# A change to a kernel

A Trainium2 kernel in raw Bass. Each change is traced through the code before it is run; then its result is given, and at the end why.

## The inputs

From the reference program:

~~~python
D_MODEL = 1024
BATCH = 1
SEQ = 512
DEPTH = 2
DEC_BATCH = 8
DEC_SEQ = 8
PAST_LEN = 4096
PAGE_SIZE = 128
N_MIXERS = 2
N_A_LAYERS = (DEPTH + 1) // 2
N_B_LAYERS = DEPTH // 2
HEAD_SIZE = 64
RWKV_HEADS = D_MODEL // HEAD_SIZE
DECAY_LORA = 64
AAA_LORA = 64
GATE_LORA = 128
GN_EPS = 6.4e-4
CONV_WIDTH = 31
LN_EPS = 1e-5
N_KEYS = 128
N_EXPERTS = N_KEYS * N_KEYS
PEER_HEADS = 8
PEER_TOPK = 16
PEER_DQ = 256
PEER_DK_HALF = PEER_DQ // 2
PEER_BLOCK = 128
RMS_EPS = 1e-6
kernel_name = "rwkv7_conformerconv_peer_hybrid_step"
_drawn_inputs = setup_inputs
def setup_inputs(seed: int = 0) -> dict:
    key = jax.random.key(seed)
    ks = iter(jax.random.split(key, 64))
    f32 = jnp.float32
    nrm = lambda shape, scale: jax.random.normal(next(ks), shape, f32) * scale
    D, A, Bn = D_MODEL, N_A_LAYERS, N_B_LAYERS
    H, N = RWKV_HEADS, HEAD_SIZE
    return {
        "x_prompt": nrm((BATCH, SEQ, D), 1.0),
        "x_sample": nrm((DEC_BATCH, DEC_SEQ, D), 1.0),
        "state_wkv": nrm((A, DEC_BATCH, H, N, N), 0.5),
        "state_shift": nrm((A, DEC_BATCH, D), 1.0),
        "state_conv": nrm((Bn, DEC_BATCH, CONV_WIDTH - 1, D), 0.5),
        "rwkv_mu": jax.random.uniform(next(ks), (A, 6, D), f32),
        "rwkv_w_rkv": nrm((A, 3, D, D), D ** -0.5),
        "rwkv_w0": nrm((A, D), 0.5) - 1.0,
        "rwkv_w1": nrm((A, D, DECAY_LORA), D ** -0.5),
        "rwkv_w2": nrm((A, DECAY_LORA, D), 0.5 * DECAY_LORA ** -0.5),
        "rwkv_a0": nrm((A, D), 0.1),
        "rwkv_a1": nrm((A, D, AAA_LORA), D ** -0.5),
        "rwkv_a2": nrm((A, AAA_LORA, D), 0.5 * AAA_LORA ** -0.5),
        "rwkv_g1": nrm((A, D, GATE_LORA), D ** -0.5),
        "rwkv_g2": nrm((A, GATE_LORA, D), GATE_LORA ** -0.5),
        "rwkv_k_k": 0.85 + nrm((A, D), 0.05),
        "rwkv_k_a": 1.0 + nrm((A, D), 0.05),
        "rwkv_r_k": nrm((A, H, N), 0.1),
        "rwkv_ln_w": 1.0 + nrm((A, D), 0.05),
        "rwkv_ln_b": nrm((A, D), 0.01),
        "rwkv_w_o": nrm((A, D, D), D ** -0.5),
        "conv_w_pw1": nrm((Bn, D, 2 * D), D ** -0.5),
        "conv_b_pw1": nrm((Bn, 2 * D), 0.01),
        "conv_w_dw": nrm((Bn, CONV_WIDTH, D), CONV_WIDTH ** -0.5),
        "conv_b_dw": nrm((Bn, D), 0.01),
        "conv_ln_g": 1.0 + nrm((Bn, D), 0.05),
        "conv_ln_b": nrm((Bn, D), 0.01),
        "conv_w_pw2": nrm((Bn, D, D), D ** -0.5),
        "conv_b_pw2": nrm((Bn, D), 0.01),
        "norm_mix": 1.0 + nrm((DEPTH, D), 0.05),
        "norm_ffn": 1.0 + nrm((DEPTH, D), 0.05),
        "peer_w_q": nrm((DEPTH, D, PEER_HEADS * PEER_DQ), D ** -0.5),
        "peer_sub_keys": nrm((DEPTH, PEER_HEADS, 2, N_KEYS, PEER_DK_HALF), PEER_DK_HALF ** -0.5),
        "peer_u": nrm((DEPTH, N_EXPERTS, D), D ** -0.5),
        "peer_v": nrm((DEPTH, N_EXPERTS, D), PEER_HEADS ** -0.5),
        "norm_final": 1.0 + nrm((D,), 0.05),
    }
def setup_inputs(seed=0):
    import zlib
    import numpy as np
    out = dict(_drawn_inputs(seed))
    spreads = {}
    factors = {'rwkv_ln_b': 2.774,
     'conv_b_pw1': 4.516,
     'conv_b_dw': 3.308,
     'conv_ln_b': 4.989,
     'conv_b_pw2': 3.636}
    for name, (base, spread) in spreads.items():
        noise = np.random.default_rng([zlib.crc32(name.encode()), seed]).standard_normal(out[name].shape)
        drawn = base * np.exp(spread * noise) if base else spread * noise
        out[name] = __import__('jax').numpy.asarray(drawn.astype(out[name].dtype))
    for name, factor in factors.items():
        out[name] = (out[name] * factor).astype(out[name].dtype)
    return out
~~~

## The kernel

This version passes the check below. Parts that the changes do not touch are left out, as marked.

~~~python
import concourse.bass as bass
from concourse import mybir
from contextlib import ExitStack
import numpy as np
F32 = mybir.dt.float32
U32 = mybir.dt.uint32
ALU = mybir.AluOpType
ACT = mybir.ActivationFunctionType
AX = mybir.AxisListType
P = 128
D = 1024
C = D // P
T = 512
SB, ST = 8, 8
NS = SB * ST
N = T + NS
HALF = N // 2
NB = T // P
HD = 64
TAPS = 31
PAST = TAPS - 1
HEADS, TOPK, NKEYS = 8, 16, 128
# ... lines 23 to 30 left out
NPAR = TAP0 + TAPS
class Steps:
    def __init__(self, sem, names, start=0, a_pass_ahead=False):
        self.sem, self.names, self.next = sem, list(names), 0
        self.start = len(self.names) if a_pass_ahead else start
    def value(self, name, i=0):
        return i * len(self.names) + (self.start + self.names.index(name) + 1)
    def all_before(self, i):
        return i * len(self.names) + self.start
    def before(self, name, i):
        assert self.start == len(self.names)
        return i * len(self.names) + (self.names.index(name) + 1)
    def begin(self, engine):
        assert self.start and self.next == 0
        engine.sem_inc(self.sem, self.start)
    def at(self, name):
        assert self.names[self.next] == name, (name, self.names[self.next])
        self.next = (self.next + 1) % len(self.names)
        return self.sem
class Region:
    def __init__(self, tensor, at=0):
        self.tensor, self.at = tensor, at
    def cut(self, *shape, parts=P, dtype=F32):
        n = int(np.prod(shape))
        view = self.tensor[0:parts, self.at:self.at + n]
        self.at += n
        assert self.at <= self.tensor.shape[1], (self.at, self.tensor.shape)
        if dtype != F32:
            view = view.bitcast(dtype)
        if len(shape) == 2:
            view = view.rearrange("p (a b) -> p a b", b=shape[1])
        if len(shape) == 3:
            view = view.rearrange("p (a b c) -> p a b c", b=shape[1], c=shape[2])
        return view
def halves(view):
    return view.rearrange("p (a b) -> p a b", b=HALF)
def of_banks(psum, bank, parts=slice(0, P)):
# ... lines 68 to 70 left out
def rmsnorm(nc, K, gain, out, store=None, ahead=()):
    n = K.name()
    x_in, constants = K.x_in, K.constants
    act_s = Steps(K.sem(f"{n}_act"), [f"square{c}" for c in range(C)] + ["root"])
    pe_s = Steps(K.sem(f"{n}_pe"), [f"summed{c}" for c in range(C)])
    dve_s = Steps(K.sem(f"{n}_dve"), [f"scaled{c}" for c in range(C)])
# ... lines 77 to 79 left out
    with nc.Block() as block:
        @block.scalar
        def _(act):
# ... lines 83 to 89 left out
            act.activation(halves(root), of_banks(K.ps, 0), ACT.Sqrt,
                                      bias=K.eps[:, 0:1], scale=1.0 / D).then_inc(act_s.at("root"), 1)
# ... lines 92 to 101 left out
        def _(dve):
# ... lines 103 to 106 left out
            for c in range(C):
                dve.scalar_tensor_tensor(out=out[:, c, :], in0=K.x[:, c, :],
                                                    scalar=K.par[:, gain, c:c + 1], in1=inv,
                                                    op0=ALU.mult, op1=ALU.mult).then_inc(dve_s.at(f"scaled{c}"), 1)
        @block.sync
        def _(sp):
            for buffer, source, loaded in ahead:
                sp.dma_start(buffer, source).then_inc(loaded, 16)
            if store is not None:
                for c in range(C):
                    sp.wait_ge(dve_s.sem, dve_s.value(f"scaled{c}"))
# ... lines 118 to 120 left out
    K.x_in, K.constants, K.level_in = [K.sem(f"x_in{j}") for j in range(C // 2)], K.sem("constants_loaded"), K.sem("level_in")
# ... lines 122 to 132 left out
def wkv(nc, K, I, normed, low_in, xm, y_out, hid_wa, hid_g, R, xm_at, wo_done, x_back, low2, prm, low_loaded, prm_loaded, wl):
# ... lines 134 to 138 left out
    at, rt, bt, kt = (factors[:, j, :] for j in range(4))
# ... lines 140 to 155 left out
    assert Q0.at <= dead_at + 3 * N
# ... lines 157 to 160 left out
    g_s = in_turn([Q3.cut(N) for _ in range(2)], Z.cut(N))
    bon = in_turn([Q3.cut(N) for _ in range(2)], Z.cut(N))
    y_s = Q3.cut(T)
    sc_state, s_tmp = [Q3.cut(P) for _ in range(2)], Q3.cut(P)
    r_tok, u_tok = Q3.cut(P), Q3.cut(P)
    yc, ysq = ([one] * (C - 1) + [Z.cut(T)] for one in (Q3.cut(T), Q3.cut(T)))
# ... lines 167 to 181 stand in the diff
        names = [f"{x}.0" for x in front.split()]
        for i in range(C):
            for x in steps:
                n = i + x.startswith("+") - x.startswith("-")
                if 0 <= n < C:
                    names.append(f"{x.lstrip('+-')}.{n}")
        return names + [f"{x[1:]}.{C - 1}" for x in steps if x.startswith("-")]
    pe_s = Steps(K.sem("wkv_pe"), passes("wa0 wa1 n1 n0 g",
                 ["bonus"] + [f"gram_{x}{e}" for x in ("L", "LT", "G", "RB", "RK") for e in range(2)]
                 + [x for l in range(1, LEVELS) for x in (f"y{l}_0", f"y{l}_1",
                                                         {1: "tok_v", 2: "tok_b", 3: "tok_k", LEVELS - 1: "+k0"}.get(l),
                                                         f"dXT{l}_0", f"dXT{l}_1") if x]
                 + "R0 +wa0 +wa1 U0 Y0 S0 R1 +k1 U1 Y1 S1 +r0 R2 U2 Y2 S2 +r1 +n1 +n0 R3 U3 +v0 Y3 S3 mean +v1 +g var".split()))
    act_s = Steps(K.sem("wkv_act"), passes("k0 k1 w0 a0 w1 a1 r0 r1 n1 n0 exps v0 v1 g",
                  ["gram_L0", "gram_L1"]
                  + [x for l in range(1, LEVELS) for x in (f"y{l}_0", f"y{l}_1",
                                                          {1: "tok_v", 2: "tok_b", 3: "tok_k"}.get(l)) if x]
                  + "+k0 R0 +w0 +a0 +w1 +a1 U0 R1 U1 +k1 +exps +r0 R2 U2 +r1 +n1 +n0 R3 U3 +v0 Y +v1 ysq +g sd".split()))
    dve_s = Steps(K.sem("wkv_dve"), passes("logs kf kk rk factors",
# ... lines 201 to 205 left out
    pool_s = Steps(K.sem("wkv_pool"), passes("", ["s_factors", "s_copies"]
                   + [f"co{l}_{e}" for l in range(1, LEVELS - 1) for e in range(2)] + ["XT_sides"]))
    assert NB == 4 and SLEVELS == 3
    ps = K.ps
    Y_AT, D_AT = P, 2 * P
    lev = lambda l, t: K.level[:, 2 * l + t, :]
    of_head = lambda e: slice(HD * e, HD * e + HD)
    of_half = lambda h: slice(h * HALF, (h + 1) * HALF)
# ... lines 214 to 227 left out
        tt, n = dve.tensor_tensor, (at.stop - at.start) // 4
# ... lines 229 to 252 left out
    with nc.Block() as block:
        @block.sync
        def _(sp):
# ... lines 256 to 258 left out
            for i in range(C):
                if i < C - 1:
                    for j, name in enumerate(("k1", "r1", "v1")):
                        if i:
                            sp.wait_ge(pe_s.sem, pe_s.value(f"{name}.{i}"))
                        else:
                            sp.wait_ge(mix_pe.sem, mix_pe.value(("key", "receptance", "value")[j]))
# ... lines 266 to 281 left out
            for j, t in enumerate((slice(0, T // 2), slice(T // 2, N))):
# ... lines 283 to 286 left out
        def _(pe):
            def project(n, src, j, h, name, bank):
                for k in range(C):
                    last = pe.matmul(ps[:, bank, 0:HALF], K.w[j][:, k, :], src[:, k, of_half(h)], start=k == 0, stop=k == C - 1)
# ... lines 291 to 293 left out
            def norm_sums(n, h):
                pe.matmul(ps[:, N_BANK[h] if n else 2 + h, 0:HALF], K.headones, sq[:, of_half(h)], start=True, stop=True).then_inc(pe_s.at(f"n{h}.{n}"), 1)
            def decay_and_rate(n, h):
                w_bank, a_bank = WA_BANK[h] if n else (2, 3)
                pe.matmul(ps[:, w_bank, 0:HALF], low2[0:HD, 0, :], hid_wa[0:HD, of_half(h)], start=True, stop=True)
                pe.matmul(ps[:, a_bank, 0:HALF], low2[HD:P, 0, :], hid_wa[HD:P, of_half(h)], start=True,
                          stop=True).then_inc(pe_s.at(f"wa{h}.{n}"), 1)
            def mixed(name, w, src, bank, k):
                pe.wait_ge(mix_dve.sem, mix_dve.value(f"{name}{k}"))
                for s in range(2):
                    last = pe.matmul(ps[:, bank + s, 0:HALF], w[:, k, :], src[:, k, of_half(s)], start=k == 0, stop=k == C - 1)
                if k == C - 1:
# ... lines 306 to 320 stand in the diff
                pe.wait_ge(low_loaded, 16)
                pe.wait_ge(mix_act.sem, mix_act.value("rate"))
                decay_and_rate(0, 0)
                for k in range(3, 6):
                    mixed("receptance", K.w[1], xm[0], 6, k)
                pe.wait_ge(act_s.sem, act_s.value("a0.0"))
                decay_and_rate(0, 1)
                for k in range(6, C):
                    mixed("receptance", K.w[1], xm[0], 6, k)
# ... lines 330 to 334 left out
                for k in range(C):
                    mixed("gate", low[:, :, P:2 * P], normed, 4, k)
                pe.wait_ge(mix_act.sem, mix_act.value("gate"))
# ... lines 338 to 362 left out
            def small_gram(i, name, left, right, bank, tiles):
                for b in range(NB):
                    for j, left_half, right_half, at_col in tiles:
                        for e in range(2):
                            col = slice(at_col + b * HD, at_col + (b + 1) * HD)
# ... lines 368 to 537 left out
        def _(act):
            def decay_and_rate(n, h):
                act.wait_ge(pe_s.sem, pe_s.value(f"wa{h}.{n}"))
                w_bank, a_bank = WA_BANK[h] if n else (2, 3)
                act.activation(sg[:, of_half(h)], ps[:, w_bank, 0:HALF], ACT.Sigmoid, bias=prm[:, W0:W0 + 1]).then_inc(act_s.at(f"w{h}.{n}"), 1)
                act.activation(av[:, of_half(h)], ps[:, a_bank, 0:HALF], ACT.Sigmoid, bias=prm[:, A0:A0 + 1]).then_inc(act_s.at(f"a{h}.{n}"), 1)
            def key(n, h):
                if n:
                    act.wait_ge(pe_s.sem, pe_s.value(f"k{h}.{n}"))
                else:
                    act.wait_ge(mix_pe.sem, mix_pe.value("key"))
                got = ps[:, K_BANK[h] if n else 4 + h, 0:HALF]
                act.activation(k_s[:, of_half(h)], got, ACT.Copy)
                act.activation(sq[:, of_half(h)], got, ACT.Square, scale=prm[:, K_K:K_K + 1]).then_inc(act_s.at(f"k{h}.{n}"), 1)
            def receptance(n, h):
                if n:
                    act.wait_ge(pe_s.sem, pe_s.value(f"r{h}.{n}"))
                else:
                    act.wait_ge(mix_pe.sem, mix_pe.value("receptance"))
                act.activation(r_s[:, of_half(h)], ps[:, R_BANK[h] if n else 6 + h, 0:HALF], ACT.Copy).then_inc(act_s.at(f"r{h}.{n}"), 1)
            def key_norm(n, h):
                act.wait_ge(pe_s.sem, pe_s.value(f"n{h}.{n}"))
                act.activation(nrm[:, of_half(h)], ps[:, N_BANK[h] if n else 2 + h, 0:HALF], ACT.Sqrt).then_inc(act_s.at(f"n{h}.{n}"), 1)
            def value(n, h):
                if n:
                    act.wait_ge(pe_s.sem, pe_s.value(f"v{h}.{n}"))
                    act.wait_ge(pool_s.sem, pool_s.value(f"s_copies.{n - 1}"))
                else:
                    act.wait_ge(mix_pe.sem, mix_pe.value("value"))
                act.activation(v_s[:, of_half(h)], ps[:, V_BANK[h] if n else h, 0:HALF], ACT.Copy).then_inc(act_s.at(f"v{h}.{n}"), 1)
            def exps(n, part):
                if part == 0:
                    act.wait_ge(dve_s.sem, dve_s.value(f"logs.{n}"))
                    act.activation(e_pos, cum, ACT.Exp, scale=-KAPPA)
                if part == 1:
                    act.activation(e_neg, cum, ACT.Exp, scale=KAPPA)
# ... lines 574 to 583 stand in the diff
            for j in range(2):
                key(0, j)
            for j in range(2):
                decay_and_rate(0, j)
            for j in range(2):
                receptance(0, j)
            key_norm(0, 1)
            key_norm(0, 0)
            for part in range(3):
                exps(0, part)
            for j in range(2):
                value(0, j)
            act.wait_ge(mix_pe.sem, mix_pe.value("gate"))
            act.activation(halves(hid_g), of_banks(ps, 4), ACT.Sigmoid).then_inc(mix_act.at("gate"), 1)
            def gate_terms(n):
                act.wait_ge(pe_s.sem, pe_s.value(f"g.{n}"))
                act.activation(halves(g_s[n]), of_banks(ps, 4), ACT.Copy).then_inc(act_s.at(f"g.{n}"), 1)
            def keep_sums(j):
                act.wait_ge(wo_summed, j + 1)
                act.activation(wo_part[:, 2 * j:2 * j + 2, :], in_two(ps[:, 4 + j, :]), ACT.Copy).then_inc(wo_kept, 1)
            gate_terms(0)
            for i in range(C):
                n, more = i + 1, i < C - 1
                for e, bank in enumerate((6, 7)):
                    act.wait_ge(pe_s.sem, pe_s.value(f"gram_L{e}.{i}"))
                    act.activation(L[:, e], by_block(ps[:, bank, 0:NB * HD]), ACT.Copy)
                    act.activation(L_low[HD:P, e], by_block(ps[HD:P, bank, NB * HD:2 * NB * HD]), ACT.Copy).then_inc(act_s.at(f"gram_L{e}.{i}"), 1)
                for l in range(1, LEVELS):
                    for g in range(2):
                        act.wait_ge(pe_s.sem, pe_s.value(f"y{l}_{g}.{i}"))
                        f = slice(0, P + HD if l < LEVELS - 1 else 2 * P)
                        act.activation(XY[g][:, :, f], ps[:, 4 * g:4 * g + 2, f], ACT.Copy).then_inc(act_s.at(f"y{l}_{g}.{i}"), 1)
                    if l <= 3:
                        j, bank, name = ((2, 6, "tok_v"), (0, 7, "tok_b"), (1, 6, "tok_k"))[l - 1]
                        act.wait_ge(pe_s.sem, pe_s.value(f"{name}.{i}"))
                        act.activation(ptok[:, j], by_block(ps[:, bank, :]), ACT.Copy).then_inc(act_s.at(f"{name}.{i}"), 1)
                def rows_R(b):
                    act.wait_ge(pe_s.sem, pe_s.value(f"R{b}.{i}"))
                    act.activation(r_tok, ps[:, 0, 0:P], ACT.Copy).then_inc(act_s.at(f"R{b}.{i}"), 1)
                def rows_U(b):
                    act.wait_ge(pe_s.sem, pe_s.value(f"U{b}.{i}"))
                    act.activation(u_tok, ps[:, 0, P:2 * P], ACT.Copy).then_inc(act_s.at(f"U{b}.{i}"), 1)
# ... lines 626 to 655 left out
                act.activation(y_s, ps[:, 1, :], ACT.Copy).then_inc(act_s.at(f"Y.{i}"), 1)
# ... lines 657 to 667 left out
                act.activation(in_two(sd[i]), ps[:, 0:2, 0:T // 2], ACT.Sqrt, bias=K.eps[:, 1:2], scale=1.0 / HD).then_inc(act_s.at(f"sd.{i}"), 1)
        @block.vector
        def _(dve):
            tt, ts, stt = dve.tensor_tensor, dve.tensor_scalar, dve.scalar_tensor_tensor
            def neighbours():
                dve.wait_ge(low_in, 32)
                hs, xs = (v[:, :, T:N].rearrange("p c (b t) -> p c b t", t=ST) for v in (normed, xx))
                tt(xx[:, :, 1:T], normed[:, :, 0:T - 1], normed[:, :, 1:T], ALU.subtract)
# ... lines 676 to 682 stand in the diff
            def logs(n):
                dve.wait_ge(prm_loaded, n * 16 + 16)
                dve.tensor_copy(ln[:, n % 2], prm[:, LN_W:LN_W + 2])
                dve.wait_ge(act_s.sem, act_s.value(f"w1.{n}"))
# ... lines 687 to 689 left out
                seqs = cum[:, T:N].rearrange("p (b t) -> p b t", t=ST)
                dve.tensor_copy(sc[:, 0:NB], blocks[:, :, P // 2 - 1])
                dve.tensor_copy(sc[:, NB:2 * NB], blocks[:, :, P - 1])
                dve.tensor_copy(sc[:, 3 * NB:3 * NB + SB], seqs[:, :, ST - 1])
                dve.drain()
                tt(sc[:, 2 * NB:3 * NB], sc[:, NB:2 * NB], sc[:, 0:NB], ALU.subtract)
                tt(blocks, blocks, unsq(sc[:, 0:NB], 2, P), ALU.subtract)
                dve.drain()
                tt(lprev, cum, sg, ALU.subtract).then_inc(dve_s.at(f"logs.{n}"), 1)
            def rated_key(n):
                dve.wait_ge(act_s.sem, act_s.value(f"{'k1' if n else 'a1'}.{n}"))
                ts(kf, av, 1.0, prm[:, K_A:K_A + 1], ALU.subtract, ALU.mult)
                dve.drain()
                stt(out=kf, in0=kf, scalar=1.0, in1=k_s, op0=ALU.add, op1=ALU.mult).then_inc(dve_s.at(f"kf.{n}"), 1)
            def reciprocal(view, part):
                w = view.shape[-1] // 4
                dve.reciprocal(view[:, part * w:(part + 1) * w], view[:, part * w:(part + 1) * w])
# ... lines 707 to 725 left out
                tt(bt, ba, e_neg, ALU.mult)
                dve.memset(sc_state[0], 0.0).then_inc(dve_s.at(f"factors.{n}"), 1)
            def last_norm(i):
# ... lines 729 to 738 stand in the diff
            for k in range(C):
                mix(2, xm[2][:, k, :], k).then_inc(mix_dve.at(f"value{k}"), 1)
            logs(0)
            rated_key(0)
            dve.wait_ge(rows_ready, 1)
            for k in range(C):
                mix(5, normed[:, k, :], k).then_inc(mix_dve.at(f"gate{k}"), 1)
            norm_floor(0)
            for part in range(4):
                reciprocal(nrm, part)
# ... lines 749 to 754 left out
            for i in range(C):
# ... lines 756 to 774 left out
                for l in range(1, LEVELS):
                    for g in range(2):
                        dve.wait_ge(pe_s.sem, pe_s.value(f"dXT{l}_{g}.{i}"))
                        if l < LEVELS - 1:
                            rows = later(XTd[:, :, 2 * g:2 * g + 2].rearrange("p e b f -> p e (b f)"), l)
                            tt(rows, rows, packed(ps[:, 4 * g:4 * g + 2, D_AT:D_AT + HD], l), ALU.add).then_inc(dve_s.at(f"XT{l}_{g}.{i}"), 1)
# ... lines 781 to 824 left out
        def _(pool):
            pool.memset(XT, 0.0).then_inc(zeroed, 1)
            pool.wait_ge(K.level_in, 16)
            for i in range(C):
                pool.wait_ge(dve_s.sem, dve_s.value(f"factors.{i}"))
                if i == 0:
                    pool.wait_ge(mix_pe.sem, mix_pe.value("gate"))
# ... lines 832 to 845 left out
                pool.tensor_copy(K.keep[:, i, 5, :], bon[i][:, T:N]).then_inc(pool_s.at(f"s_copies.{i}"), 1)
# ... lines 847 to 865 left out
def retrieval_and_conv(nc, K, I, wo_done, wo_part, x_back, last_norm_of_half):
    RING, DIAGS, LEAD, COLS = 11, 8, 2, 12
# ... lines 868 to 874 left out
    PASSES = [(p, head) for p in range(4) for head in range(HEADS)]
# ... lines 876 to 880 left out
    R = Region(K.arena)
# ... lines 882 to 888 left out
    q_sb, s_sb = R.cut(2, 3 * P), R.cut(5, 2 * NKEYS)
# ... lines 890 to 899 left out
    part = R.cut(2, TOPK)
    idx = R.cut(4, TOPK, dtype=U32)
    neg_max, gate, share, gate_sum, gate_inv = R.cut(4), R.cut(4, TOPK), R.cut(4, TOPK), R.cut(4), R.cut(4)
# ... lines 903 to 908 left out
    prods = Region(K.arena, z_at).cut(ST // 2, SB, TAPS)
# ... lines 910 to 913 left out
    ups, us_rows = [R.cut(PAST + 2 * P) for _ in range(2)], [R.cut(PAST + ST, SB) for _ in range(2)]
# ... lines 915 to 928 left out
    here = [K.sem(f"here{j}") for j in range(RING)]
    dotted, diag_ready, row_done = K.sem("dotted"), K.sem("diag_ready"), K.sem("row_done")
    index_ready, topped, exped, shared, staged = (K.sem(x) for x in ("index_ready", "topped", "exped", "shared", "staged"))
    wq_loaded, pw_loaded = K.sem("w_q_loaded"), K.sem("w_pw1_loaded")
# ... lines 933 to 941 stand in the diff
        return [f"{n}.{x}{r}" for r in range(rounds(half) if x != "copy" or half == 0 else 6)]
    TASKS = [("linear", "wA", 0), ("norm", "n0A", 0), ("tok", "k0A", 0), ("samples", "s", 1),
             ("linear", "wB", 1), ("norm", "n0B", 1), ("tok", "k0B", 1),
             ("flush", "f0A", 0), ("norm", "m1A", 0), ("conv", "cA", 0), ("norm", "n1A", 0), ("tok", "k1A", 0),
# ... lines 946 to 982 left out
    pe_b, act_b, dve_b = Steps(K.sem("bg_pe"), pe_names), Steps(K.sem("bg_act"), act_names), Steps(K.sem("bg_dve"), dve_names)
    last_out = ("n0A", "n0B", "n1A", "n1B")
    ps = K.ps
# ... lines 986 to 1011 left out
    with nc.Block() as block:
        @block.sync
        def _(sp):
            tick = Tick()
            def load_query(q):
                p, head = PASSES[q]
                if q:
                    sp.wait_ge(ask_pe.sem, ask_pe.value(over_asked(q - 1)))
                sp.dma_start(K.w9_both, I["w_q"][p // 2, head]).then_inc(wq_loaded, 16)
# ... lines 1021 to 1062 left out
            def store(n, c):
                sp.wait_ge(dve_b.sem, dve_b.value(f"{n}.glu{c}"))
                sp.dma_start(I["o_conv_p"][c], ups[c % 2][:, 2 * P:2 * P + PAST]).then_inc(stored, 16)
                sp.dma_start(I["o_conv_s"][c], us_rows[c % 2][:, ST:ST + PAST, :]).then_inc(stored, 16)
# ... lines 1067 to 1104 left out
        def _(pool):
            pool.memset(spare, 0.0).then_inc(row_done, RING)
            for s, (p, head, u) in enumerate(SEQ):
# ... lines 1108 to 1115 left out
        def _(pe):
            tick = Tick()
            def query(q, j, piece):
                p, head = PASSES[q]
                half = p % 2
                if piece == 0:
                    pe.wait_ge(wq_loaded, 16 * q + 16)
                    if j == 0 and head == 0:
                        pe.wait_ge(dve_b.sem, dve_b.value(f"{last_out[p]}.out{C - 1}"))
                    if j:
                        pe.wait_ge(ask_act.sem, ask_act.value(f"q0_{q}"))
                    elif q:
                        pe.wait_ge(ask_act.sem, ask_act.value(over_asked(q - 1)))
                for k in range(4 * piece, 4 * piece + 4):
# ... lines 1130 to 1135 stand in the diff
                    for j in range(2):
                        col = (2 * i + j) * NKEYS
                        last = pe.matmul(ps[:, 7, col:col + NKEYS], q_sb[:, j, b * P:(b + 1) * P], K.w9[j][:, C, :],
                                         start=True, stop=True)
                last.then_inc(ask_pe.at(f"{name}{q}"), 1)
            def ask(q, row):
                if row in (0, 1):
                    query(q, 0, row)
                if row in (5, 6):
                    query(q, 1, row - 5)
                if row == 10:
                    score(q, "s", (0, 1))
                if row == 14 and PASSES[q][0] % 2:
                    score(q, "t", (2,))
# ... lines 1150 to 1310 left out
            def conv(n, half, t):
                w = WIDTH[half]
                gate = ps[:, 5, w:2 * w] if half == 0 else ps[:, 6, 0:w]
                total = ps[:, 6 if half == 0 else 4, 0:w]
                part = ps[:, 5 + half, 0:2 * P]
# ... lines 1316 to 1380 left out
                yield from norm(f"m1{x}", half, t["norm"], end)
                yield from conv(f"c{x}", half, t)
                yield from norm(f"n1{x}", half, t["norm2"], f"c{x}.into_x{C - 1}")
                yield from to_tokens(f"k1{x}", half, t["tok"], f"n1{x}")
# ... lines 1385 to 1392 stand in the diff
                ask(1, row)
            for p in range(4):
                work = beside(p)
                for s in range(len(SEQ)):
                    if SEQ[s][0] != p:
                        continue
                    for j in range(PICKS[SEQ[s][2]]):
                        combine_row(s, j)
                        n = START[s] + j
                        for q in range(2, len(PASSES)):
                            ask(q, n - ASK[q])
# ... lines 1404 to 1415 left out
        def _(act):
            tick = Tick()
            def take_query(q, j):
                w = WIDTH[PASSES[q][0] % 2]
                act.wait_ge(ask_pe.sem, ask_pe.value(f"q{j}_{q}"))
                last = act.activation(q_sb[:, j, 0:w], ps[:, 7, 0:w], ACT.Copy)
# ... lines 1422 to 1427 stand in the diff
                if p >= 2 or head:
                    before = (p, head - 1, u + n - 1) if head else (p - 2, HEADS - 1, u + n - 1)
                    act.wait_ge(topped, SEQ.index(before) + 1)
                act.activation(s_sb[:, u:u + n, :], ps[:, 7, 0:n * 2 * NKEYS].rearrange("p (b f) -> p b f", b=n),
                               ACT.Copy).then_inc(ask_act.at(f"{name}{q}"), 1)
            def ask(q, row):
                half = PASSES[q][0] % 2
                if row == 4:
                    take_query(q, 0)
                if row == 9:
                    take_query(q, 1)
                if row == 13:
                    take_scores(q, "s", 2 * half, 2)
                if row == 17 and half:
                    take_scores(q, "t", NB, 1)
            def softmax(s):
                act.wait_ge(topped, s + 1)
                act.activation(neg_max[:, s % 4:s % 4 + 1], best_v[:, s % 4, 0:1], ACT.Copy, scale=-1.0)
                act.drain()
                act.activation(gate[:, s % 4, :], best_v[:, s % 4, :], ACT.Exp, bias=neg_max[:, s % 4:s % 4 + 1],
                               accum_out=gate_sum[:, s % 4:s % 4 + 1]).then_inc(exped, 1)
            def pair(s, j):
# ... lines 1450 to 1460 left out
                for k in range(2):
                    c = (g + k) % COLS
                    act.wait_ge(row_done, g + k + 1 + RING - DIAGS)
                    act.activation(diag[:, (g + k) % DIAGS, :], K.ident2, ACT.Copy, scale=coef[:, c:c + 1]).then_inc(diag_ready, 1)
            def stage(p, u):
                s = last_of(p, u)
                act.wait_ge(row_done, RING + START[s] + PICKS[u])
                if u < NB:
                    act.activation(tok[p % 2][:, u % 2, :].rearrange("p (a b) -> p a b", a=2),
                                   ps[:, 2 * (u % 2):2 * (u % 2) + 2, :], ACT.Copy).then_inc(staged, 1)
                else:
                    act.activation(tok[1][:, 2, 0:512], ps[:, 4, :], ACT.Copy).then_inc(staged, 1)
            def norm(n, half, at, x_ready):
# ... lines 1474 to 1479 left out
                act.activation(root[:, 0:WIDTH[half]], ps[:, 5, 0:WIDTH[half]], ACT.Sqrt, bias=K.eps[:, 0:1],
                               scale=1.0 / D).then_inc(act_b.at(f"{n}.root"), 1)
            def samples(n, t):
                in_pairs = lambda view: view.rearrange("p (m f) -> p m f", m=2)
                for b, t0 in enumerate(t["batch"]):
# ... lines 1485 to 1489 left out
                    act.activation(s_uv, got[:, :, 1, :], ACT.Copy).then_inc(act_b.at(f"{n}.tok.{b}"), 1)
                    yield from tick.until(t0 + 7)
                    act.wait_ge(pe_b.sem, pe_b.value(f"{n}.y1.{b}"))
                    act.activation(sy, ps[:, 4, 0:4 * NS].rearrange("p (m f) -> p m f", f=NS), ACT.Copy).then_inc(act_b.at(f"{n}.y1.{b}"), 1)
                    yield from tick.until(t0 + 14)
                    act.wait_ge(pe_b.sem, pe_b.value(f"{n}.y2.{b}"))
                    act.activation(sy[:, 0:2, :], in_pairs(ps[:, 4, 0:2 * NS]), ACT.Copy).then_inc(act_b.at(f"{n}.y2.{b}"), 1)
# ... lines 1497 to 1508 left out
                act.activation(s_sq.rearrange("p c t -> p (c t)"), ps[:, 4, :], ACT.Sqrt, bias=K.eps[:, 1:2],
                               scale=1.0 / HD).then_inc(act_b.at(f"{n}.root"), 1)
# ... lines 1511 to 1514 left out
            def root_unit(u, at):
# ... lines 1516 to 1518 left out
                act.activation(root[:, cols_h], ps[:, SUM_BANK[u], 0:cols_h.stop - cols_h.start], ACT.Sqrt, bias=K.eps[:, 0:1],
                               scale=1.0 / D).then_inc(act_b.at(f"zB{u}.root"), 1)
            def to_tokens(n, half, at, norm_name):
                yield from tick.until(at)
                if half:
                    act.wait_ge(dve_b.sem, dve_b.value(f"{norm_name}.out{C - 1}"))
                    act.activation(twice.rearrange("p c (e f) -> p c e f", e=2),
                                   unsq(h[1][:, :, 2 * P:2 * P + NS], 2, 2), ACT.Copy).then_inc(act_b.at(f"{n}.twice"), 1)
                for i, u in enumerate(UNITS[half]):
                    for e in range(2):
# ... lines 1529 to 1531 left out
                        act.activation(tok[half][:, i, e * 512:(e + 1) * 512], ps[:, BANK[e], :],
                                       ACT.Copy).then_inc(act_b.at(f"{n}.copy{r}"), 1)
            def conv(n, half, t):
                w = WIDTH[half]
                gate_in = ps[:, 5, w:2 * w] if half == 0 else ps[:, 6, 0:w]
                part = ps[:, 5 + half, 0:2 * P]
                for c in range(C):
# ... lines 1539 to 1549 left out
                    act.activation(sg[:, 0:w], gate_in, ACT.Sigmoid, bias=K.par[:, B_PG, c:c + 1]).then_inc(act_b.at(f"{n}.gated{c}"), 1)
                    yield from tick.until(at + t["chunk"] + 4)
                    act.wait_ge(pe_b.sem, pe_b.value(f"{n}.tapped{c}"))
                    act.activation(cv[half][:, c, 0:2 * P], part, ACT.Identity,
                                   bias=K.par[:, B_DW, c:c + 1]).then_inc(act_b.at(f"{n}.tap_sum{c}"), 1)
# ... lines 1555 to 1560 left out
                act.activation(root[:, 0:w], ps[:, 5, 0:w], ACT.Sqrt, bias=K.eps[:, 2:3], scale=1.0 / D).then_inc(act_b.at(f"{n}.root"), 1)
                for c in range(C):
                    yield from tick.until(t["ln"] + 14 + c // 2)
                    act.wait_ge(dve_b.sem, dve_b.value(f"{n}.scaled{c}"))
                    act.activation(cv[half][:, c, :], cv[half][:, c, :], ACT.Silu, bias=K.par[:, CLN_B, c:c + 1],
                                   scale=K.par[:, CLN_G, c:c + 1]).then_inc(act_b.at(f"{n}.silu{c}"), 1)
# ... lines 1567 to 1581 left out
                yield from norm(f"m1{x}", half, t["norm"], lambda c: end)
                yield from conv(f"c{x}", half, t)
                yield from norm(f"n1{x}", half, t["norm2"], lambda c: f"c{x}.into_x{C - 1}")
                yield from to_tokens(f"k1{x}", half, t["tok"], f"n1{x}")
# ... lines 1586 to 1593 stand in the diff
                ask(1, row)
            softmax(0)
            softmax(1)
            for p in range(4):
                work = beside(p)
                for s in range(len(SEQ)):
# ... lines 1600 to 1602 left out
                    for j in range(0, picks, 2):
# ... lines 1604 to 1612 left out
                        for q in range(2, len(PASSES)):
                            ask(q, n - ASK[q])
                            ask(q, n + 1 - ASK[q])
# ... lines 1616 to 1626 left out
        def _(dve):
# ... lines 1628 to 1643 left out
            def rank_keys(s):
                top16([(s_sb[:, SEQ[s][2], j * NKEYS:(j + 1) * NKEYS], swork[j], top_v[:, j, :], top_i[:, j, :])
# ... lines 1646 to 1654 left out
            def find_experts(s):
# ... lines 1656 to 1659 left out
                dve.tensor_reduce(out=part, in_=hit, op=ALU.add, axis=AX.X)
                dve.drain()
                b = s % 4
                for e, q in enumerate((slice(0, P),) if SEQ[s][2] < NB else (slice(0, NS), slice(NS, P))):
                    n = slice(0, TOPK) if SEQ[s][2] < NB else slice(e * HALFK, (e + 1) * HALFK)
                    last = stt(out=idx[q, b, 0:n.stop - n.start], in0=part[q, 0, n], scalar=float(NKEYS), in1=part[q, 1, n],
                               op0=ALU.mult, op1=ALU.add)
                last.then_inc(index_ready, 1)
            def choose(s, piece):
# ... lines 1669 to 1675 stand in the diff
                if piece == 2:
                    find_experts(s)
            def weigh(s):
                b = s % 4
# ... lines 1680 to 1682 left out
                if SEQ[s][2] < NB:
                    ts(share[:, b, :], gate[:, b, :], gate_inv[:, b:b + 1], None, ALU.mult).then_inc(shared, 1)
                else:
                    for e in range(2):
                        q = slice(e * NS, (e + 1) * NS)
                        last = ts(share[q, b, 0:HALFK], gate[q, b, e * HALFK:(e + 1) * HALFK], gate_inv[q, b:b + 1],
                                  None, ALU.mult)
                    last.then_inc(shared, 1)
            def dot(s, j):
# ... lines 1692 to 1697 left out
                row = ring[:, g % RING, 0:D]
                stt(out=row, in0=row, scalar=1.0, in1=tok[p % 2][:, UNITS[p % 2].index(u), :], op0=ALU.mult, op1=ALU.mult,
# ... lines 1700 to 1827 left out
            def conv(n, half, t):
                w = WIDTH[half]
                def glu(c, up, us):
# ... lines 1831 to 1836 left out
                    else:
# ... lines 1838 to 1842 left out
                        stt(out=us[:, :, PAST:], in0=ps[:, 5, 2 * P:w].rearrange("p (b t) -> p b t", t=ST),
                            in1=sg[:, 2 * P:w].rearrange("p (b t) -> p b t", t=ST), **how).then_inc(dve_b.at(f"{n}.glu{c}"), 1)
# ... lines 1845 to 1883 left out
                for c in range(C):
                    yield from tick.until(at + 3 + c // 4)
                    tt(cv[half][:, c, :], cv[half][:, c, :], mean[:, 0:w], ALU.subtract).then_inc(dve_b.at(f"{n}.centred{c}"), 1)
# ... lines 1887 to 1890 left out
                for c in range(C):
                    yield from tick.until(at + 13 + c // 4)
                    tt(cv[half][:, c, :], cv[half][:, c, :], root[:, 0:w], ALU.mult).then_inc(dve_b.at(f"{n}.scaled{c}"), 1)
# ... lines 1894 to 1964 left out
        self.par = sb("par", [P, NPAR, C])
# ... lines 1966 to 1974 left out
        self.ps = ctx.enter_context(nc.psum_tensor("psum", [P, 8, 512], F32))[:, :, :]
        cut = Region(self.cst)
# ... lines 1977 to 1981 left out
        self.w9 = [self.wbuf[:, j * (C + 1):(j + 1) * (C + 1), :] for j in range(3)]
        self.w = [w[:, 0:C, :] for w in self.w9]
        self.w9_both = self.wbuf[:, 0:2 * (C + 1), :]
    def sem(self, name):
        return self.ctx.enter_context(self.nc.semaphore(name))
# ... lines 1987 to 1993 left out
def build(nc, I):
    with ExitStack() as ctx:
        K = Kernel(nc, ctx)
# ... lines 1997 to 1999 left out
        K.small = K.arena[:, ARENA - 4 * N:ARENA]
        load_constants(nc, K, I)
        wo_done, x_back = K.sem("w_o_done"), [K.sem(f"x_back{j}") for j in range(2)]
        R = Region(K.arena, work)
# ... lines 2004 to 2010 left out
        K.low_at = ARENA - 4 * N - C * (2 * P + 2 * SB + 1)
        X = Region(K.arena, K.low_at)
        K.low, K.shift, K.new_shift = X.cut(C, 2 * P), X.cut(C, SB), X.cut(C, 1 + SB)
        low_loaded = K.sem("low1_loaded")
        rmsnorm(nc, K, NMIX0, h, ahead=[(K.low, I["low1"], low_loaded), (K.shift, I["shift"], low_loaded)] + first)
# ... lines 2016 to 2037 left out
def kernel(**inputs):
# ... lines 2039 to 2046 left out
    rows = [*a["rwkv_mu"][0], a["rwkv_w0"][0], a["rwkv_a0"][0], a["rwkv_k_k"][0], a["rwkv_k_a"][0],
# ... lines 2048 to 2051 left out
    par = np.stack(rows).reshape(NPAR, C, P)
# ... lines 2053 to 2060 left out
        both = np.concatenate([chunks(a["peer_w_q"][j]), keys[:, :, None, :]], axis=2)
# ... lines 2062 to 2083 left out
    I = {k: nc.dram_tensor(f"in_{k}", v.shape, F32, kind="ExternalInput").ap() for k, v in arrays.items()}
# ... lines 2085 to 2098 left out
~~~

## The check

Each version is built for the chip and then run in the instruction-level simulator with its race detector on. The run must end, and the outputs must be finite and agree with the reference within bounds. A version can fail by a data race, a semaphore race, a deadlock, NaN or inf, wrong values, a read of memory that it has not written, or a refusal by the build. The simulator fills memory that was never written with NaN and refuses most reads of bytes that still belong to an earlier tile.

## Change 1, to the kernel above

~~~diff
--- before.py
+++ after.py
@@ -167,15 +167,14 @@
     sd = ysq
     assert Z.at <= xm_at + 3 * C * N
     M = Region(K.arena, tmp_at)
-    tmp = [[M.cut(N) for _ in range(2)] for _ in range(2)]
+    low_mu = M.cut(C, P)
     assert M.at <= l_at + 4 * NB * HD and K.low_at >= g_at
     low, shift, new_shift = K.low, K.shift, K.new_shift
     xx = K.x
     rows_ready, shift_stored = K.sem("mix_rows_ready"), K.sem("mix_stored")
-    mix_dve = Steps(K.sem("mix_dve"), [f"{x}{k}" for k in range(C) for x in ("rate", "key")]
-                    + [f"{x}{k}" for x in ("receptance", "value", "gate") for k in range(C)])
-    mix_pe = Steps(K.sem("mix_pe"), [f"hidden{k}" for k in range(C)] + ["key", "receptance", "value", "gate"])
-    mix_act = Steps(K.sem("mix_act"), ["rate", "gate"])
+    mix_dve = Steps(K.sem("mix_dve"), ["steps"] + [f"{x}{k}" for x in ("key", "receptance", "value", "gate") for k in range(C)])
+    mix_pe = Steps(K.sem("mix_pe"), ["hidden", "key", "receptance", "value", "gate"])
+    mix_act = Steps(K.sem("mix_act"), ["scaled", "rate", "gate"])
     p_stored, zeroed = (K.sem(f"wkv_{x}") for x in ("p_stored", "zeroed"))
     wo_loaded, wo_summed, wo_kept, y_half = (K.sem(x) for x in ("w_o_loaded", "w_o_summed", "w_o_kept", "y_half"))
     def passes(front, steps):
@@ -306,15 +305,18 @@
                     last.then_inc(mix_pe.at(name), 1)
             def first_front():
                 pe.wait_ge(low_in, 32)
+                for weights, rows in ((low, normed), (low_mu, xx)):
+                    if rows is xx:
+                        pe.wait_ge(mix_dve.sem, mix_dve.value("steps"))
+                        pe.wait_ge(mix_act.sem, mix_act.value("scaled"))
+                    for k in range(C):
+                        for s in range(2):
+                            last = pe.matmul(ps[:, s, 0:HALF], weights[:, k, 0:P], rows[:, k, of_half(s)],
+                                             start=rows is normed and k == 0, stop=rows is xx and k == C - 1)
+                last.then_inc(mix_pe.at("hidden"), 1)
                 for j in range(3):
                     pe.wait_ge(wl[j], 16)
                 for k in range(C):
-                    pe.wait_ge(mix_dve.sem, mix_dve.value(f"rate{k}"))
-                    for s in range(2):
-                        for j in range(2):
-                            last = pe.matmul(ps[of_head(j), s, 0:HALF], low[:, k, of_head(j)], tmp[k % 2][j][:, of_half(s)],
-                                             start=k == 0, stop=k == C - 1)
-                    last.then_inc(mix_pe.at(f"hidden{k}"), 1)
                     mixed("key", K.w[0], xm[1], 4, k)
                 for k in range(3):
                     mixed("receptance", K.w[1], xm[0], 6, k)
@@ -574,10 +576,16 @@
                 if part == 2:
                     act.activation(e_prev, lprev, ACT.Exp, scale=-KAPPA)
                     act.activation(esc[:, n], sc, ACT.Exp, scale=-KAPPA).then_inc(act_s.at(f"exps.{n}"), 1)
+            act.wait_ge(low_in, 32)
+            for k in range(C):
+                for j in range(2):
+                    last = act.activation(low_mu[:, k, of_head(j)], low[:, k, of_head(j)], ACT.Copy,
+                                          scale=K.par[:, MU0 + 3 + j, k:k + 1])
+            last.then_inc(mix_act.at("scaled"), 1)
             act.activation(new_shift[:, :, 0:1], normed[:, :, T - 1:T], ACT.Copy)
             act.activation(new_shift[:, :, 1:], normed[:, :, T:N].rearrange("p c (b t) -> p c b t", t=ST)[:, :, :, ST - 1], ACT.Copy)
             act.drain().then_inc(rows_ready, 1)
-            act.wait_ge(mix_pe.sem, mix_pe.value(f"hidden{C - 1}"))
+            act.wait_ge(mix_pe.sem, mix_pe.value("hidden"))
             act.activation(halves(hid_wa[0:64, :]), of_banks(ps, 0, slice(0, 64)), ACT.Tanh)
             act.activation(halves(hid_wa[64:P, :]), of_banks(ps, 0, slice(64, P)), ACT.Copy).then_inc(mix_act.at("rate"), 1)
             act.wait_ge(prm_loaded, 16)
@@ -676,7 +684,8 @@
                 ts(xx[:, :, 0:1], normed[:, :, 0:1], -1.0, None, ALU.mult)
                 tt(xs[:, :, :, 0], shift, hs[:, :, :, 0], ALU.subtract)
                 for c in range(C):
-                    tt(xs[:, c, :, 1:ST], hs[:, c, :, 0:ST - 1], hs[:, c, :, 1:ST], ALU.subtract)
+                    last = tt(xs[:, c, :, 1:ST], hs[:, c, :, 0:ST - 1], hs[:, c, :, 1:ST], ALU.subtract)
+                last.then_inc(mix_dve.at("steps"), 1)
                 dve.drain()
             def mix(mu, out, k):
                 return stt(out=out, in0=xx[:, k, :], scalar=K.par[:, MU0 + mu, k:k + 1], in1=normed[:, k, :], op0=ALU.mult, op1=ALU.add)
@@ -729,10 +738,6 @@
                 yield from norm_of_half(dve, i, slice(0, T))
             neighbours()
             for k in range(C):
-                if k >= 2:
-                    dve.wait_ge(mix_pe.sem, mix_pe.value(f"hidden{k - 2}"))
-                mix(3, tmp[k % 2][0], k)
-                mix(4, tmp[k % 2][1], k).then_inc(mix_dve.at(f"rate{k}"), 1)
                 mix(1, xm[1][:, k, :], k).then_inc(mix_dve.at(f"key{k}"), 1)
             for k in range(C):
                 mix(0, xm[0][:, k, :], k).then_inc(mix_dve.at(f"receptance{k}"), 1)
@@ -933,9 +938,11 @@
     s_loaded, s_stored = K.sem("s_state_loaded"), K.sem("s_state_stored")
     bl, small, stored, out_stored = ([K.sem(f"bg_w{j}") for j in range(2)], [K.sem(f"conv_state{j}") for j in range(2)],
                                      K.sem("conv_stored"), K.sem("y_stored"))
-    asked = [f"{x}{q}" for q, (p, _) in enumerate(PASSES) for x in (("q0_", "q1_", "s") if p % 2 == 0 else ("q0_", "q1_", "s", "t"))]
+    by_unit = ["q0_0", "q1_0", "r0_0", "s0", "r1_0", "t0"]
+    asked = by_unit + [f"{x}{q}" for q, (p, _) in enumerate(PASSES) if q
+                       for x in (("q0_", "q1_", "s") if p % 2 == 0 else ("q0_", "q1_", "s", "t"))]
     ask_pe, ask_act = Steps(K.sem("ask_pe"), asked), Steps(K.sem("ask_act"), asked)
-    over_asked = lambda q: f"{'s' if PASSES[q][0] % 2 == 0 else 't'}{q}"
+    over_asked = lambda q: f"{'s' if q and PASSES[q][0] % 2 == 0 else 't'}{q}"
     each = lambda n, x: [f"{n}.{x}{c}" for c in range(C)]
     rounds = lambda half: 4 if half == 0 else 5
     def turned(n, half, x):
@@ -1130,6 +1137,26 @@
                     last = pe.matmul(ps[:, 7, 0:WIDTH[half]], K.w9[j][:, k, :], h[half][:, k, :], start=k == 0, stop=k == C - 1)
                 if piece == 1:
                     last.then_inc(ask_pe.at(f"q{j}_{q}"), 1)
+            def first_query():
+                def part(name, u, j):
+                    for k in range(C):
+                        last = pe.matmul(ps[:, 7, (2 * u + j) * P:(2 * u + j + 1) * P], K.w9[j][:, k, :], h[0][:, k, u * P:(u + 1) * P],
+                                         start=k == 0, stop=k == C - 1)
+                    last.then_inc(ask_pe.at(f"{name}{j}_0"), 1)
+                def scores(name, u, query):
+                    pe.wait_ge(ask_act.sem, ask_act.value(query))
+                    for j in range(2):
+                        col = (2 * u + j) * NKEYS
+                        last = pe.matmul(ps[:, 0, col:col + NKEYS], q_sb[:, j, u * P:(u + 1) * P], K.w9[j][:, C, :], start=True, stop=True)
+                    last.then_inc(ask_pe.at(name), 1)
+                pe.wait_ge(wq_loaded, 16)
+                pe.wait_ge(dve_b.sem, dve_b.value(f"{last_out[0]}.out{C - 1}"))
+                part("q", 0, 0)
+                part("q", 0, 1)
+                part("r", 1, 0)
+                scores("s0", 0, "q1_0")
+                part("r", 1, 1)
+                scores("t0", 1, "r1_0")
             def score(q, name, local):
                 pe.wait_ge(ask_act.sem, ask_act.value(f"q1_{q}" if name == "s" else f"s{q}"))
                 for i, b in enumerate(local):
@@ -1385,8 +1412,7 @@
             tick.now = 10 ** 6
             for _ in norm("n0A", 0, 0, f"wA.into_x{C // 2 - 1}"):
                 pass
-            for row in range(15):
-                ask(0, row)
+            first_query()
             for _ in to_tokens("k0A", 0, 0, "n0A"):
                 pass
             for row in range(15):
@@ -1422,6 +1448,20 @@
                 if PASSES[q][0] % 2:
                     last = act.activation(q_sb[:, j, w:w + NS], ps[:, 7, w - NS:w], ACT.Copy)
                 last.then_inc(ask_act.at(f"q{j}_{q}"), 1)
+            def take_first_query():
+                def part(name, u, j):
+                    act.wait_ge(ask_pe.sem, ask_pe.value(f"{name}{j}_0"))
+                    act.activation(q_sb[:, j, u * P:(u + 1) * P], ps[:, 7, (2 * u + j) * P:(2 * u + j + 1) * P],
+                                   ACT.Copy).then_inc(ask_act.at(f"{name}{j}_0"), 1)
+                def scores(name, u):
+                    act.wait_ge(ask_pe.sem, ask_pe.value(name))
+                    act.activation(s_sb[:, u, :], ps[:, 0, 2 * u * NKEYS:2 * (u + 1) * NKEYS], ACT.Copy).then_inc(ask_act.at(name), 1)
+                part("q", 0, 0)
+                part("q", 0, 1)
+                part("r", 1, 0)
+                scores("s0", 0)
+                part("r", 1, 1)
+                scores("t0", 1)
             def take_scores(q, name, u, n):
                 p, head = PASSES[q]
                 act.wait_ge(ask_pe.sem, ask_pe.value(f"{name}{q}"))
@@ -1586,8 +1626,7 @@
             tick.now = 10 ** 6
             for _ in norm("n0A", 0, 0, lambda c: f"wA.into_x{c // 2}"):
                 pass
-            for row in range(18):
-                ask(0, row)
+            take_first_query()
             for _ in to_tokens("k0A", 0, 0, "n0A"):
                 pass
             for row in range(18):
@@ -1669,7 +1708,7 @@
                 p, head, u = SEQ[s]
                 if piece == 0:
                     q = p * HEADS + head
-                    dve.wait_ge(ask_act.sem, ask_act.value(f"{'s' if u < NB else 't'}{q}"))
+                    dve.wait_ge(ask_act.sem, ask_act.value(f"{'s' if u < NB and (q or u == 0) else 't'}{q}"))
                     rank_keys(s)
                 if piece == 1:
                     rank_pairs(s)
~~~

### Trace

1. The hunks, in order.
- `tmp` becomes `low_mu = M.cut(C, P)`. `mix_dve` gains `steps` and loses `rate{k}`; `mix_pe` has a single `hidden`; `mix_act` gains `scaled`.
- PE `first_front`: 32 matmuls into banks 0 and 1, `low` on `normed`, then `low_mu` on `xx`.
- ACT: 16 scaled copies from `low` into `low_mu`, ending in `scaled`.
- DVE `neighbours`: the last `tt` increments `steps`.
- DVE: `mix(3, …)`, `mix(4, …)` and the `hidden{k - 2}` wait are removed.
- `asked` starts with `by_unit`; `over_asked(0)` becomes `t0`.
- PE `first_query`: banks 7 and 0, `q_sb`, `h[0]`, `K.w9`.
- PE calls it in place of `ask(0, row)`.
- ACT `take_first_query`: bank 7 to `q_sb`, bank 0 to `s_sb`.
- ACT calls it in place of `ask(0, row)`.
- DVE `choose` waits for `t0` when q = 0 and u = 1.

2. Algebra of the hidden layer. The old operand was `xx*mu + normed`, contracted over partitions with `low[:, k, of_head(j)]`. Now the sum is `low`ᵀ·`normed` + (mu·`low`)ᵀ·`xx`. `K.par[:, MU0 + 3 + j, k:k + 1]` is a per-partition scale along the contraction axis. j = 0 takes mu 3 and j = 1 takes mu 4, as `tmp[..][0]` and `tmp[..][1]` did. Output partitions 0 to 63 and 64 to 127 come from weight columns 0:64 and 64:128, so the layout is unchanged. `low_mu` needs 8·128 = 1024 words against 4·576 = 2304 for `tmp`, so the assert on `M.at` holds.

3. Accumulation flags. `start` is true for `normed`, k = 0, with s = 0 and s = 1, once per bank. `stop` is true for `xx`, k = 7. Each bank holds one group of 16 matmuls with 288 columns, inside one bank.

4. Orders in `wkv`. PE reads `low_mu` after `mix_act.value("scaled")` = 1, carried by the last of the 16 copies. It reads `xx` after `mix_dve.value("steps")` = 1, carried by the last write of `neighbours`. ACT reads `low` after `act.wait_ge(low_in, 32)`. Neither `scaled` nor `steps` waits on PE, so no cycle forms. `rate` = 2 and `gate` = 3 are looked up by name, and `at` is called in list order: `scaled`, `rate`, `gate`; `hidden`, `key`.

5. What went with the removed wait? `hidden{k - 2}` guarded reuse of `tmp`, which is gone. Can PE still be reading `normed` when `mix(5, normed[:, k, :], k)` overwrites it? That mix follows `logs(0)`, which waits for `w1.0`. ACT issues `decay_and_rate(0, 1)` after its wait on `hidden`, which completes the PE reads. The cut laid over the `tmp_at` bytes, and the later load into `xx`, sit in lines left out.

6. Semaphore values of the first query. Both `ask_pe` and `ask_act` count `q0_0` = 1, `q1_0` = 2, `r0_0` = 3, `s0` = 4, `r1_0` = 5, `t0` = 6, `q0_1` = 7. PE's calls give `q0_0`, `q1_0`, `r0_0`, `s0`, `r1_0`, `t0`, and ACT's give the same, so the asserts in `at` hold. PE waits for ACT 2 and ACT 5. ACT waits for PE 1 to 6 in turn. PE reaches 3 without ACT; ACT reaches 2 from PE 2; PE then reaches 5; ACT reaches 5; PE reaches 6. No deadlock.

7. Bank 7, run by hand. PE writes:
- `part("q", 0, 0)`: columns 0:128, then ask_pe = 1.
- `part("q", 0, 1)`: columns 128:256, then 2.
- `part("r", 1, 0)`: columns 256:384, then 3.
- `part("r", 1, 1)`: columns 384:512, then 5.

ACT reads columns 0:128 after PE 1, 128:256 after PE 2, 256:384 after PE 3 and 384:512 after PE 5. All four slices lie in `ps[:, 7, …]` on all 128 partitions, so they share every quadrant.

8. Is ACT's read of columns 0:128 ordered against PE's write of columns 128:256? ACT is released by ask_pe = 1. PE goes from `part("q", 0, 0)` straight into `part("q", 0, 1)`, and `part` contains no wait. In the passing code `query` has `if j: pe.wait_ge(ask_act.sem, ask_act.value(f"q0_{q}"))` before bank 7 is written again; `first_query` has no such line. PE's first wait on ACT is `q1_0` inside `scores("s0", …)`, after three parts. So the read of 0:128 is unordered against the 16 matmuls of the second and third parts, and it is released exactly as they start. The Trainium skill, "PSUM — Partial Sum Buffer", states that a TensorE write and a ScalarE read in one bank and quadrant collide even on disjoint columns, and that the guard must go by bank rather than by address. This is an unordered bank conflict on every schedule.

9. Further pairs of the same kind. ACT's read of 128:256 (after PE 2) is unordered against the write of 256:384. ACT's read of 256:384 (`r0_0`) is unordered against `part("r", 1, 1)`, since PE has by then waited only for ACT 2. In bank 0, `s0` writes columns 0:256 and ACT reads them after PE 4. `t0` writes 256:512 after ACT 5, which follows ACT's `s0` copy in its FIFO queue, so that pair is ordered.

10. Values, had the conflict no effect. Each part opens with `start=k == 0`, which clears the bank's written-bits, but the earlier group is complete by then and its data stays. `scores` reads `q_sb[:, 0 and 1, 0:128]` after ACT 2 and `q_sb[:, 0 and 1, 128:256]` after ACT 5, each after both writes. `s_sb[:, u, :]` takes 256 columns from `2*u*NKEYS`, matching `col`.

11. Downstream waits. `choose` for q = 0, u = 0 waits for `s0`; for u = 1 it waits for `t0` = 6, which writes `s_sb[:, 1, :]`. `load_query(1)` waits for PE `t0`, the last reader of `K.w9`. `query(1, 0, 0)` waits for ACT `t0`, which closes reuse of bank 7. Bank 0 is next written by `combine_row`, whose waits are left out. The PE side of `to_tokens` and its `BANK` are left out too.

12. Forecast. The `wkv` rewrite is equal in value and its new reads are closed by `scaled` and `steps`. The step names agree, so the build should accept the kernel, and no cycle was found. The fault is in `first_query`: ACT reads `ps[:, 7, 0:128]` after `q0_0` while PE writes `ps[:, 7, 128:256]` with no wait between them, and two more such pairs follow. The bytes are disjoint, so the report rests on the conflict being judged by bank, as the hardware rule has it. The expected first failure is a PSUM bank conflict on bank 7, reported as a data race.

Verdict before the run: it fails with a data race (chance of passing: 17 in 100).

### Result

The version failed with a data race.

~~~text
PsumBankConflict: PSUM bank conflict (core 0): Activation READ(psum) and the earlier PE WRITE(psum) both use PSUM bank 7, partitions 0-31, and nothing orders them: the earlier instruction is PE instruction #3753 and engine Activation is only synchronized with PE instructions through #3744.
Prior Instruction I-11657 :  PE Matmult out=[dt.float32@psum_set+3840:[[4096, 128], [1, 128]]] in=[dt.float32@arena_set+128:[[42346, 128], [1, 128]], dt.float32@wbuf_set:[[3456, 128], [1, 128]]] start_tensor_calc=True stop_tensor_calc=False tile_size=(128, 128) tile_position=(0, 0) 
Current Instruction I-19898 : ACT Activation wait:S[ask_pe]>=1 out=[dt.float32@arena_set+32256:[[42346, 128], [1, 128]]] in=[dt.float32@psum_set+3584:[[4096, 128], [1, 128]], 0, 1, 0] func=ActivationFunctionType.Copy  update:S[ask_act]++1
~~~

## Trying a fix

Step 8 found it: Activation's read at psum_set+3584, released by S[ask_pe]>=1, meets PE's write at psum_set+3840, #3753, with synchronization only through #3744. Each later bank 7 part, step 9's pairs included, must await the copy of the part before it.

~~~diff
--- before.py
+++ after.py
@@ -1153,7 +1153,10 @@
                 pe.wait_ge(dve_b.sem, dve_b.value(f"{last_out[0]}.out{C - 1}"))
                 part("q", 0, 0)
+                pe.wait_ge(ask_act.sem, ask_act.value("q0_0"))
                 part("q", 0, 1)
+                pe.wait_ge(ask_act.sem, ask_act.value("q1_0"))
                 part("r", 1, 0)
                 scores("s0", 0, "q1_0")
+                pe.wait_ge(ask_act.sem, ask_act.value("r0_0"))
                 part("r", 1, 1)
                 scores("t0", 1, "r1_0")
~~~

PE now waits for ACT 1, 2 and 3 before the second, third and fourth parts; ACT reaches each from PE 1, 2 and 3, so no cycle forms and no count changes. Bank 0's two score groups were already ordered. The main remaining risk is ACT's `t0` read of bank 0 meeting the first write of `to_tokens`, whose `BANK` is left out; banks 5 and 6 are likely there. Chance of passing: 84 in 100.

The patched version passed the check.

The pass confirms that the three waits cure the conflict in the simulator; the patched version was not run on a chip. They give up the overlap of a query part's copy with the next part's matmuls, while the order of work by unit stays. The wait on `q1_0` inside `scores("s0", 0, "q1_0")` is now redundant. The forecast's banks 5 and 6 for `to_tokens` were a guess at left-out lines, which the pass does not show.

## Why change 1 failed

The Trainium skill, "PSUM — Partial Sum Buffer", decides it: a TensorE write and a ScalarE read in one bank and quadrant must be ordered, even on disjoint columns. Before the change, `query` had `if j: pe.wait_ge(ask_act.sem, ask_act.value(f"q0_{q}"))` ahead of the second write to bank 7.

On a chip, by that page, overlapping accesses end the run with status 1004, and colliding reads mostly return wrong data.

The trace in hindsight. Step 8 decided it; its "16 matmuls of the second and third parts" include the reported one. Step 12 names the write to `ps[:, 7, 128:256]`, while the message names the one to columns 256:384. Its "two more such pairs follow" is false: three follow, namely read 0:128 with write 256:384, read 128:256 with write 256:384, and read 256:384 with write 384:512. The patched version has none of them.

Step 11's "Bank 0 is next written by `combine_row`" was a guess, since `BANK` is left out. Step 5 left the reuse of `tmp_at` and `xx` to left-out lines; the patched version keeps the `wkv` hunks and passes, which settles that for the simulator. The message confirms that conflicts are judged by bank.

To carry over. When a matmul output is split into column slices of one PSUM bank so that another engine can copy early, check each read against every later PE write to that bank and quadrant. Disjoint columns do not help; a semaphore wait, a separate bank or a separate quadrant does.
